# A change to a kernel

A Trainium2 kernel in raw Bass. Each change is traced through the code before it is run; then its result is given, and at the end why.

## The inputs

From the reference program:

~~~python
D_MODEL = 1024
BATCH = 1
SEQ = 512
DEPTH = 2
DEC_BATCH = 1
DEC_SEQ = 32
PAST_LEN = 1024
CHUNK = 64
N_MIXERS = 2
N_SB_LAYERS = (DEPTH + N_MIXERS - 1) // N_MIXERS
N_RW_LAYERS = DEPTH // N_MIXERS
SB_HEADS = 16
SB_HEAD_DIM = D_MODEL // SB_HEADS
Q_BLOCK = 128
RW_HEAD_DIM = 64
RW_HEADS = D_MODEL // RW_HEAD_DIM
RW_DECAY_LORA = max(32, int(round(1.8 * D_MODEL ** 0.5 / 32)) * 32)
RW_AAA_LORA = max(32, int(round(1.8 * D_MODEL ** 0.5 / 32)) * 32)
RW_MV_LORA = max(32, int(round(1.3 * D_MODEL ** 0.5 / 32)) * 32)
RW_GATE_LORA = max(32, int(round(0.6 * D_MODEL ** 0.8 / 32)) * 32)
RW_GN_EPS = 64e-5
N_MEM = 256
XA_HEADS = 4
XA_HEAD_DIM = D_MODEL // XA_HEADS
FFN_HIDDEN = ((8 * D_MODEL // 3 + 255) // 256) * 256
NORM_EPS = 1e-6
kernel_name = 'hybrid_stickbreak_rwkv7_stream'
~~~

The reference program's inputs, by name, type and shape:

~~~text
x_prompt: float32 [1, 512, 1024]
x_sample: float32 [1, 32, 1024]
mem_prompt: float32 [1, 256, 1024]
cache_sb_k: float32 [1, 1, 1024, 16, 64]
cache_sb_v: float32 [1, 1, 1024, 16, 64]
state_rwkv_wkv: float32 [1, 1, 16, 64, 64]
state_rwkv_shift: float32 [1, 1, 1024]
cache_mem_k: float32 [2, 1, 256, 4, 256]
cache_mem_v: float32 [2, 1, 256, 4, 256]
norm_mix: float32 [2, 1024]
norm_xattn: float32 [2, 1024]
norm_ffn: float32 [2, 1024]
norm_mem: float32 [2, 1024]
norm_final: float32 [1024]
sb_w_qkv: float32 [1, 1024, 3072]
sb_w_o: float32 [1, 1024, 1024]
rw_mu: float32 [1, 6, 1024]
rw_w_r: float32 [1, 1024, 1024]
rw_w_k: float32 [1, 1024, 1024]
rw_w_v: float32 [1, 1024, 1024]
rw_w_o: float32 [1, 1024, 1024]
rw_w0: float32 [1, 1024]
rw_w1: float32 [1, 1024, 64]
rw_w2: float32 [1, 64, 1024]
rw_a0: float32 [1, 1024]
rw_a1: float32 [1, 1024, 64]
rw_a2: float32 [1, 64, 1024]
rw_v0: float32 [0, 1024]
rw_v1: float32 [0, 1024, 32]
rw_v2: float32 [0, 32, 1024]
rw_g1: float32 [1, 1024, 160]
rw_g2: float32 [1, 160, 1024]
rw_k_k: float32 [1, 1024]
rw_k_a: float32 [1, 1024]
rw_r_k: float32 [1, 16, 64]
rw_lnx_w: float32 [1, 1024]
rw_lnx_b: float32 [1, 1024]
xa_w_q: float32 [2, 1024, 1024]
xa_w_kv: float32 [2, 1024, 2048]
xa_w_o: float32 [2, 1024, 1024]
ffn_w_gate_up: float32 [2, 1024, 5632]
ffn_w_down: float32 [2, 2816, 1024]
~~~

## The kernel

This version passes the check below. Parts that the changes do not touch are left out, as marked.

~~~python
from contextlib import ExitStack, contextmanager
import numpy as np
import concourse.bass as bass
from concourse import mybir
F32 = mybir.dt.float32
F32R = mybir.dt.float32r
I32 = mybir.dt.int32
BF16 = mybir.dt.bfloat16
ALU = mybir.AluOpType
ACT = mybir.ActivationFunctionType
AX_X = mybir.AxisListType.X
P = 128
D = 1024
KT = D // P
SEQ = 512
DEC = 32
T = SEQ + DEC
HALF = T // 2
PAST = 1024
NMEM = 256
HD = 64
PAIRS = D // P
XH = 4
# ... lines 24 to 29 left out
REGION = KT * T
# ... lines 31 to 35 left out
AHEAD = 2
SEMS_KEPT = 60
PRIMED = 1
# ... lines 39 to 41 left out
class Job:
    def __init__(self, n, kt, src, moving=None, parts=None, kp=P, m=lambda u: P, slot=lambda u: u,
# ... lines 44 to 47 left out
        self.bank = lambda q: 2 * q
# ... lines 49 to 62 left out
def done(c, job, u, it=0):
    return c.unit_done[u % RING], it * job.rounds + (job.base + u // RING + 1)
def out_of(c, job, u, it=0):
# ... lines 66 to 72 left out
class Parts:
    def __init__(self, c, high, low, k=KT, t=T, high_at=0):
        self.high = c.region(high, k, t, high_at, F32R)
        self.full, self.low = c.region(low, k, t), c.region(low, k, t, dtype=F32R)
class Core:
    def __init__(self, nc, ctx, ins, outs):
        self.nc, self.ctx, self.ins, self.outs = nc, ctx, ins, outs
        self.base = self.base_of(nc)
        ctx.enter_context(nc.sbuf_tensor("arena", [P, 10 * REGION], F32))
        self.views = {}
        self.ring, self.ring_r = self.aliased("weight_ring", [P, RING, UNIT_KT, P])
        self.high, self.high_r = self.aliased("weights_high", [P, 2, UNIT_KT, P])
        self.psum = ctx.enter_context(nc.psum_tensor("psum", [P, 8, 512], F32))
# ... lines 86 to 94 left out
        for sem in self.slot_emptied:
# ... lines 96 to 105 left out
    def sem(self, name, primed=False):
        self.stage_sems.append(self.nc.alloc_semaphore(f"{name}_{self.stages}"))
        if primed:
            self.nc.sync.sem_inc(self.stage_sems[-1], PRIMED)
        return self.stage_sems[-1]
# ... lines 111 to 122 left out
    def tile(self, name, shape, dtype=F32):
        return self.ctx.enter_context(self.nc.sbuf_tensor(name, shape, dtype))
# ... lines 125 to 136 left out
def take_low(c, low, full, high):
    return c.nc.vector.tensor_tensor(low, full, high.bitcast(F32), ALU.subtract)
# ... lines 139 to 155 left out
def multiply_unit(c, pe, job, it, u, x_ready=None, beside=None):
# ... lines 157 to 167 left out
        high, low = c.high_r[:, s % 2], c.ring_r[:, s]
# ... lines 169 to 191 left out
def split_unit(c, dve, job, it, u):
    s, n = u % RING, job.kt(u)
    full, low, high = c.ring[:, s, 0:n, :], c.ring_r[:, s, 0:n, :], c.high_r[:, s % 2, 0:n, :]
# ... lines 195 to 228 left out
class Split:
    def __init__(self, c, name, full, high, low):
        self.c, self.full, self.high_part, self.low_part = c, full, high, low
        self.high, self.low = c.sem(name + "_high"), c.sem(name + "_low")
# ... lines 233 to 248 left out
class Follow:
    def __init__(self, c, name, x, job, closing, gain=None, high=None, low=None):
        self.c, self.x, self.job, self.closing = c, x, job, closing
        self.gain, self.high_part, self.low_part = gain, high, low
        self.sq = [c.flat(9, T, at=i * T) for i in range(2)]
        self.total, self.inv, self.root = (c.flat(9, T, at=i * T) for i in (3, 4, 5))
        self.squared, self.totalled = c.sem(name + "_squared"), c.sem(name + "_totalled")
        self.high, self.low = c.sem(name + "_high"), c.sem(name + "_low")
        self.summed, self.meaned, self.inverted = (c.sem(name + x) for x in ("_summed", "_meaned", "_inverted"))
    def inverse(self):
        return self.inv.rearrange("p (a b) -> p a b", a=2)
    def add(self, dve, k):
        u, it = self.closing(k)
# ... lines 262 to 272 left out
    def take_low(self, dve, k):
        dve.wait_ge(self.high, k + 1)
        self.c.nc.vector.scalar_tensor_tensor(out=self.low_part[:, k, :], in0=self.x[:, k, :], scalar=self.gain[:, k:k + 1],
                                              in1=self.high_part[:, k, :].bitcast(F32), op0=ALU.mult, op1=ALU.subtract).then_inc(self.low, 1)
# ... lines 277 to 288 left out
    def take_root(self, act):
        nc, c = self.c.nc, self.c
        act.wait_ge(self.summed, 1)
        nc.scalar.activation(self.root.rearrange("p (a b) -> p a b", a=2), c.psum[:, 6:8, 0:HALF], ACT.Ln, scale=1.0 / D,
                             bias=c.eps[:, 0:1]).then_inc(self.meaned, 1)
        act.wait_ge(self.meaned, 1)
        nc.scalar.activation(self.inv, self.root, ACT.Exp, scale=-0.5).then_inc(self.inverted, 1)
class Norm:
    def __init__(self, c, name, x, gain, parts, tokens=T):
# ... lines 298 to 303 left out
        self.high, self.low = c.sem(name + "_high"), c.sem(name + "_low")
        self.meaned, self.rooted, self.inverted = (c.sem(name + x) for x in ("_meaned", "_rooted", "_inverted"))
    def inverse(self):
# ... lines 307 to 345 left out
def project(c, job, nxt, by_vector, by_scalar, beside=None, norm=None, by_pool=None, starts=None):
# ... lines 347 to 355 left out
        def _(sp):
            stream_weights(c, sp, job, nxt)
        @block.tensor
        def _(pe):
            if norm:
                norm.tensor(pe)
            multiply_units(c, pe, job, norm)
        if by_pool:
            @block.gpsimd
            def _(pool):
                by_pool(pool)
# ... lines 367 to 394 left out
def scaled_to(c, dst, norm, scale=1.0):
# ... lines 396 to 414 left out
class Selects:
    def __init__(self, c, name):
        self.nc, self.done, self.steps = c.nc, c.sem(name), 0
# ... lines 418 to 430 left out
def constants(c, rows, vectors):
    nc = c.nc
    c.ident = c.tile("ident", [P, P])
# ... lines 434 to 442 left out
        def _(act):
            rows.load(act)
        @block.sync
        def _(sp):
            vectors.load(sp, 0, 7)
        @block.gpsimd
        def _(pool):
            for t, v in ((c.ident, 1.0), (c.ones, 1.0), (c.later, -1.0)):
                sel.fill(pool, t, v)
            for i, value in enumerate((EPS, GN_EPS)):
                sel.step(pool, nc.gpsimd.memset(c.eps[:, i:i + 1], value))
            sel.keep(pool, c.ident[:], [[-1, P]], ALU.is_equal, 0, 1)
            sel.keep(pool, c.later[:], [[-1, P]], ALU.is_ge, 0, 1)
        @block.vector
        def _(dve):
            dve.wait_ge(sel.done, sel.steps)
            nc.vector.tensor_copy(c.ident_bf[:], c.ident[:]).then_inc(cast, 1)
            nc.vector.tensor_scalar(c.later_r[:], c.later[:], HD ** 0.5, None, ALU.mult).then_inc(cast, 1)
            nc.vector.tensor_scalar(c.neg_ones_r[:], c.ones[:], -HD ** 0.5, None, ALU.mult).then_inc(cast, 1)
            nc.vector.tensor_scalar(c.barred[:], c.later[:], float(2 ** 100), None, ALU.mult).then_inc(cast, 1)
            dve.wait_ge(cast, 4)
# ... lines 464 to 493 left out
class Vectors:
    def __init__(self, c):
        self.c = c
        self.stack = [c.flat(5, P), c.flat(5, P, at=P)[0:56, :]]
        self.landed, self.turned, self.copied = c.nc.alloc_semaphore("vectors_landed"), c.sem("vectors_turned"), c.sem("vectors_copied")
# ... lines 499 to 511 left out
    def turn(self, pe, bank):
        c = self.c
        pe.wait_ge(self.landed, 16 * len(self.loads))
        c.nc.tensor.transpose(c.psum[:, bank, 0:P], self.stack[0], c.ident[:])
        c.nc.tensor.transpose(c.psum[:, bank, P:P + 56], self.stack[1], c.ident[0:56, 0:56]).then_inc(self.turned, 1)
    def copy(self, dve, bank):
        dve.wait_ge(self.turned, 1)
        self.c.nc.vector.tensor_copy(self.c.columns[:], self.c.psum[:, bank, 0:P + 56]).then_inc(self.copied, 1)
class Rows:
    def __init__(self, c, sources, stage, x, junk, stats, diag, inv, high, low):
        self.c, self.sources, self.stage, self.x, self.junk = c, sources, stage, x, junk
        self.total, self.root, self.inv_rows = (stats[:, 8 * i:8 * i + len(sources)] for i in range(3))
        self.diag, self.inv, self.high_part, self.low_part = diag, inv, high, low
        self.landed = [c.nc.alloc_semaphore(f"x_rows_landed{m}") for m in range(len(sources))]
        self.turned, self.copied, self.high, self.low = (c.sem("x_" + n) for n in ("turned", "copied", "high", "low"))
        self.squared, self.rooted, self.inverted, self.spread, self.summed, self.ready = (
            c.sem("x_" + n) for n in ("squared", "rooted", "inverted", "diagonal", "inverse_spread", "inverse_ready"))
        self.fills = [(m, k) for m in range(len(sources)) for k in (0, 4)]
    def inverse(self):
# ... lines 531 to 534 left out
    def bank(self, i):
        return self.c.psum[:, 2 + i % 6, :]
    def turn(self, pe, i):
# ... lines 538 to 545 left out
    def copy(self, dve, i):
        m, k = self.fills[i]
        w = self.sources[m].shape[0]
        dve.wait_ge(self.turned, i + 1)
        self.c.nc.vector.tensor_copy(self.x[:, k:k + 4, m * P:m * P + w],
                                     self.bank(i).rearrange("p (j t) -> p j t", j=4)[:, :, 0:w]).then_inc(self.copied, 1)
# ... lines 552 to 560 left out
    def take_low(self, dve, gain, k):
        dve.wait_ge(self.high, k + 1)
        self.c.nc.vector.scalar_tensor_tensor(out=self.low_part[:, k, :], in0=self.x[:, k, :], scalar=gain[:, k:k + 1],
                                              in1=self.high_part[:, k, :].bitcast(F32), op0=ALU.mult, op1=ALU.subtract).then_inc(self.low, 1)
# ... lines 565 to 567 left out
        nc.scalar.activation(self.root, self.total, ACT.Ln, scale=1.0 / D, bias=self.c.eps[:, 0:1]).then_inc(self.rooted, 1)
        act.wait_ge(self.rooted, 1)
        nc.scalar.activation(self.inv_rows, self.root, ACT.Exp, scale=-0.5).then_inc(self.inverted, 1)
# ... lines 571 to 595 left out
def project_qkv(c, job, nxt, x_rows, vectors, qkv, k_rows, v_rows, k_new, v_new, by_pool, past_loads, k_stored, v_stored):
# ... lines 597 to 599 left out
    rows_turned, rows_copied, cleared = c.sem("qkv_rows_turned"), c.sem("qkv_rows_copied"), c.sem("new_rows_cleared")
# ... lines 601 to 603 left out
    def bank(f):
        return c.psum[:, 6 + f % 2, :]
    nc.scalar.preload_act_table_set("natural_log_exp_and_others")
    with c.stage() as block:
# ... lines 608 to 618 left out
        def _(pe):
            def turn(f):
# ... lines 621 to 642 left out
        def _(pool):
            nc.gpsimd.memset(x_rows.total[:, KEY_TILES:], 0.0).then_inc(cleared, 1)
            pool.wait_ge(cleared, 1)
            nc.gpsimd.memset(v_new, 0.0).then_inc(cleared, 1)
            x_rows.make_diagonals(pool)
            by_pool(pool)
# ... lines 649 to 691 left out
class Past:
    def __init__(self, c, k_at, v_at):
        self.c = c
        self.k, self.v = ([t.rearrange("p (t n) -> p t n", t=PAST_TILES) for t in at] for at in (k_at, v_at))
        self.k_landed, self.v_landed = ([c.nc.alloc_semaphore(f"past_{x}_landed{i}") for i in range(2)] for x in "kv")
# ... lines 697 to 702 left out
def stick_breaking(c, q, k, v_rows, v_new, past, o, spaces, v_stored, nxt):
# ... lines 704 to 706 left out
    def part(n, dtypes=(F32,)):
# ... lines 708 to 728 left out
    heads = [slice(0, HD), slice(HD, P)]
# ... lines 730 to 733 left out
    scored = {x: c.sem("scored_" + x) for x in ("x", "y", "s")}
# ... lines 735 to 738 left out
    o_done, o_copied, so_done, so_copied = c.sem("o_done"), c.sem("o_copied"), c.sem("sample_o_done"), c.sem("sample_o_copied")
    with c.stage() as block:
# ... lines 741 to 751 left out
        def _(pool):
            nc.gpsimd.memset(q_new, 0.0).then_inc(cleared, 1)
            pool.wait_ge(cleared, 1)
            for h, r in enumerate(heads):
                nc.gpsimd.tensor_copy(q_new[r, :, h * DEC:(h + 1) * DEC], q[r, :, SEQ:T]).then_inc(queries_padded, 1)
        @block.tensor
        def _(pe):
            mm = nc.tensor.matmul
# ... lines 760 to 941 left out
        def _(act):
            def exp(u, p):
                act.wait_ge(capped[u], p + 1)
                nc.scalar.activation(es[p % 2][u], es[p % 2][u], ACT.Exp, scale=HD ** -0.5).then_inc(exp_taken[u], 1)
# ... lines 946 to 992 left out
class Memory:
    def __init__(self, c, name, source, gain, rows, junk, stats, high, low):
        self.c, self.source, self.gain, self.rows, self.junk = c, source, gain, rows, junk
        self.total, self.root, self.inv = (stats[:, 2 * i:2 * i + 2] for i in range(3))
        self.high_part, self.low_part = high, low
        self.landed, self.squared, self.rooted, self.inverted, self.scaled, self.turned, self.high, self.low = (
            c.sem(name + x) for x in ("_landed", "_squared", "_rooted", "_inverted", "_scaled", "_turned", "_high", "_low"))
# ... lines 1000 to 1009 left out
        nc.scalar.activation(self.root, self.total, ACT.Ln, scale=1.0 / D, bias=self.c.eps[:, 0:1]).then_inc(self.rooted, 1)
        act.wait_ge(self.rooted, 1)
        nc.scalar.activation(self.inv, self.root, ACT.Exp, scale=-0.5).then_inc(self.inverted, 1)
# ... lines 1013 to 1015 left out
    def tile(self, k):
        return self.c.psum[:, 6 + k // 2 % 2, (k % 2) * NMEM:(k % 2 + 1) * NMEM]
    def turn(self, pe, g):
# ... lines 1019 to 1030 left out
    def take_low(self, dve, g):
        dve.wait_ge(self.high, 2 * g + 2)
        for k in (2 * g, 2 * g + 1):
            self.c.nc.vector.scalar_tensor_tensor(out=self.low_part[:, k, :], in0=self.tile(k), scalar=self.gain[:, k:k + 1],
                                                  in1=self.high_part[:, k, :].bitcast(F32), op0=ALU.mult, op1=ALU.subtract).then_inc(self.low, 1)
def mix_and_query(c, name, layer, o, kv, xq, nxt, mem, norm, kv_out, kv_rows, q_out, cached, s_kt, stored, split=None):
# ... lines 1037 to 1039 left out
    cached_landed, rows_turned, rows_copied = c.sem(name + "_cached_landed"), c.sem(name + "_rows_turned"), c.sem(name + "_rows_copied")
    cached_turned, cached_copied = c.sem(name + "_cached_turned"), c.sem(name + "_cached_copied")
    MT = NMEM // P
    with c.stage() as block:
        @block.sync
        def _(sp):
            stream_weights(c, sp, o, xq)
            stream_weights(c, sp, xq, kv)
            stream_weights(c, sp, kv, nxt)
        @block.tensor
        def _(pe):
            def turn_rows(i):
                pe.wait_ge(*out_of(c, kv, 4 * i + 3))
                if i == 0:
                    pe.wait_ge(cached_copied, 4)
                else:
                    pe.wait_ge(rows_copied, MT * i)
# ... lines 1057 to 1087 left out
        def _(pool):
            norm.pool(pool)
        @block.vector
        def _(dve):
            if split:
                split.vector(dve)
            for u in range(o.per):
# ... lines 1095 to 1101 left out
                if 2 <= u <= 5:
                    mem.take_low(dve, u - 2)
            norm.take_low(dve, KT - 1)
            for u in range(xq.per):
                dve.wait_ge(*done(c, xq, u))
                if u + AHEAD < xq.per:
                    split_unit(c, dve, xq, 0, u + AHEAD)
                else:
                    split_unit(c, dve, kv, 0, u + AHEAD - xq.per)
                if u == 0:
                    dve.wait_ge(norm.inverted, 1)
                nc.vector.scalar_tensor_tensor(out=halves(q_out[:, u:u + 1, :]), in0=psum_of(c, xq, u), scalar=(D // XH) ** -0.5,
                                               in1=norm.inverse(), op0=ALU.mult, op1=ALU.mult).then_inc(c.slot_emptied[xq.slot(u)], 1)
            for u in range(kv.per - AHEAD):
                dve.wait_ge(*done(c, kv, u))
                split_unit(c, dve, kv, 0, u + AHEAD)
        @block.scalar
        def _(act):
            def copy_rows(i):
                for m in range(MT):
                    act.wait_ge(rows_turned, MT * i + m + 1)
                    nc.scalar.copy(kv_rows[:, m, 4 * i * P:4 * (i + 1) * P], c.psum[:, 6 + m, :]).then_inc(rows_copied, 1)
# ... lines 1124 to 1137 left out
            for g in range(4):
                act.wait_ge(cached_turned, g + 1)
                nc.scalar.copy(s_kt[:, 2 * g:2 * g + 2, :], c.psum[:, 6 + g % 2, :].rearrange("p (j n) -> p j n", j=2)).then_inc(cached_copied, 1)
            for u in range(kv.per):
                act.wait_ge(*done(c, kv, u))
                nc.scalar.copy(kv_out[:, u, :], psum_of(c, kv, u)).then_inc(c.slot_emptied[kv.slot(u)], 1)
                if u in (7, 11, 15):
                    copy_rows(u // 4 - 1)
            copy_rows(3)
            act.wait_ge(rows_copied, 4 * MT)
            for i, out in enumerate(("prompt_mem_k", "prompt_mem_v")):
                act.dma_start(c.outs[out][layer, 0].rearrange("(m p) h d -> p m (h d)", p=P), kv_rows[:, :, i * D:(i + 1) * D]).then_inc(stored, 16)
def cross_attention(c, name, q, kv, kv_rows, s_kt, s_v, o, scratch, rows_stored, nxt):
    nc = c.nc
# ... lines 1152 to 1157 stand in the diff
        for w in spaces:
            if w[2] >= n:
                ap = c.flat(w[0], n, at=w[1])
                w[1] += n
# ... lines 1162 to 1299 stand in the diff
        job.begin(c)
    silu_taken, multiplied, high, low, scaled = (c.sem(name + x) for x in (
        "_silu_taken", "_multiplied", "_hidden_high", "_hidden_low", "_scaled"))
    down.ready = {0: (low, 8), 1: (low, 15), 2: (low, FT)}
    def two(ap):
        return ap.rearrange("p (a b) -> p a b", a=2)
    def gate(it, i):
        nc.vector.wait_ge(*done(c, up, 2 * i, it))
        nc.vector.tensor_tensor(two(gated[:, i, :]), c.psum[:, 4 * i:4 * i + 2, 0:HALF], norm.inverse(),
                                ALU.mult).then_inc(c.slot_emptied[2 * i], 1)
    def multiply(it, i):
        full, tile_high, tile_low = (t[:, bass.ds(it * 2 + i, 1), :] for t in (hidden.full, hidden.high, hidden.low))
        nc.vector.wait_ge(*done(c, up, 2 * i + 1, it))
        nc.vector.tensor_tensor(halves(full), c.psum[:, 4 * i + 2:4 * i + 4, 0:HALF], norm.inverse(),
# ... lines 1314 to 1320 left out
        take_low(c, tile_low, full, tile_high).then_inc(low, 1)
    with c.stage() as block:
        @block.sync
        def _(sp):
            stream_weights(c, sp, o, up)
            stream_weights(c, sp, up, down)
            stream_weights(c, sp, down, nxt)
        @block.tensor
        def _(pe):
# ... lines 1330 to 1339 left out
            with pe.Fori(1, up.iters) as it:
                for u in range(RING):
                    multiply_unit(c, pe, up, it, u)
            with pe.Fori(0, down.iters) as it:
# ... lines 1344 to 1347 left out
        def _(pool):
            norm.pool(pool)
            tail.pool(pool)
# ... lines 1351 to 1365 left out
        def _(dve):
# ... lines 1367 to 1376 left out
            dve.wait_ge(norm.inverted, 1)
# ... lines 1378 to 1403 left out
            dve.wait_ge(tail.inverted, 1)
            for k in range(KT):
                nc.vector.scalar_tensor_tensor(out=out[:, k, :], in0=tail.x[:, k, :], scalar=tail.gain[:, k:k + 1], in1=tail.inv,
                                               op0=ALU.mult, op1=ALU.mult).then_inc(scaled, 1)
            dve.wait_ge(scaled, KT)
class Mix:
    def __init__(self, c, name, h, xx, m, parts):
        self.c, self.h, self.xx, self.m, self.parts = c, h, xx, m, parts
        self.mixed, self.high, self.low = c.sem(name + "_mixed"), c.sem(name + "_high"), c.sem(name + "_low")
# ... lines 1413 to 1419 left out
    def take_low(self, dve, k):
        dve.wait_ge(self.high, k + 1)
        take_low(self.c, self.parts.low[:, k, :], self.parts.full[:, k, :], self.parts.high[:, k, :]).then_inc(self.low, 1)
def time_mix(c, r, k, v, h, xx, mixed, parts, A, B, R, K, V, bonus, gate_low):
# ... lines 1424 to 1442 left out
    lanes = [slice(0, HD), slice(HD, P)]
# ... lines 1444 to 1449 left out
    with c.stage() as block:
# ... lines 1451 to 1539 left out
        def _(dve):
# ... lines 1541 to 1591 left out
            def keys(p):
# ... lines 1593 to 1617 left out
            def weigh(p):
                dve.wait_ge(s["bonus_summed"], p + 1)
                dve.wait_ge(*out_of(c, v, p))
                dve.wait_ge(s["a_done"], p + 1)
                nc.vector.tensor_tensor(halves(bonus[:, p:p + 1, :]), c.psum[:, 6:8, 0:HALF], halves(V[:, p:p + 1, :]), ALU.mult).then_inc(s["bonus_done"], 1)
# ... lines 1623 to 1720 left out
class Quad:
    def __init__(self, take, q):
# ... lines 1723 to 1733 left out
        self.turned, self.x = take(L), take(L)
        self.w, self.u = take(L), take(L)
        self.state, self.faded = [take(L), take(L)], take(L)
def wkv(c, spaces, A, B, R, K, V, y, stored):
    nc = c.nc
    chunks = 1 + SEQ // L
    last = chunks - 1
# ... lines 1741 to 1767 left out
    def bank(q, b, n=L):
        return c.psum[:, 4 * q + b, 0:4 * n].rearrange("p (j n) -> p j n", j=4)
# ... lines 1770 to 1776 left out
    wide = c.flat(1, 6 * REGION).rearrange("p (r n) -> p r n", r=6)
# ... lines 1778 to 1784 left out
    with c.stage() as block:
        @block.sync
        def _(sp):
            sp.dma_start(rows_in.rearrange("i k (h j) -> i k h j", h=2), state_in).then_inc(landed, 16)
            for g in range(2):
                sp.wait_ge(final_copied, 2 * g + 2)
                sp.dma_start(state_out[g], rows_out[g].rearrange("i k (h j) -> i k h j", h=2)).then_inc(stored, 16)
# ... lines 1792 to 1938 left out
        def _(pe):
            mm, tr = nc.tensor.matmul, nc.tensor.transpose
# ... lines 1941 to 1946 left out
            def turn(dst, src):
                return four(dst, src, lambda j: c.ident64)
# ... lines 1949 to 1952 left out
            for i in range(chunks):
# ... lines 1954 to 1960 left out
                def scores(dst, lhs, z):
# ... lines 1962 to 2076 left out
class GroupNorm:
    def __init__(self, c, y, bonus, gate_low, gate_w, parts):
# ... lines 2079 to 2081 left out
        self.high, self.low = c.sem("gn_high"), c.sem("gn_low")
# ... lines 2083 to 2121 left out
    def bias(self, act, p):
# ... lines 2123 to 2130 left out
        nc.scalar.activation(inv, inv, ACT.Exp, scale=-0.5).then_inc(self.inverted, 1)
# ... lines 2132 to 2134 left out
    def scale(self, dve, p):
# ... lines 2136 to 2145 left out
    def take_low(self, dve, p):
        dve.wait_ge(self.high, p + 1)
        take_low(self.c, self.parts.low[:, p, :], self.parts.full[:, p, :], self.parts.high[:, p, :]).then_inc(self.low, 1)
def gate_and_query(c, name, layer, o, kv, xq, nxt, gn, mem, norm, kv_out, kv_rows, q_out, cached, s_kt, stored, states_stored):
# ... lines 2150 to 2152 left out
    cached_landed, rows_turned, rows_copied = c.sem(name + "_cached_landed"), c.sem(name + "_rows_turned"), c.sem(name + "_rows_copied")
    cached_turned, cached_copied = c.sem(name + "_cached_turned"), c.sem(name + "_cached_copied")
    MT = NMEM // P
    with c.stage() as block:
        @block.sync
        def _(sp):
            mem.load(sp)
            gn.load(sp)
            for u in range(RING):
                load_unit(c, sp, kv, 0, u)
            stream_weights(c, sp, kv, o)
            stream_weights(c, sp, o, xq)
            stream_weights(c, sp, xq, nxt)
# ... lines 2166 to 2221 left out
        def _(pool):
            norm.pool(pool)
        @block.vector
        def _(dve):
# ... lines 2226 to 2250 left out
            for u in range(xq.per):
# ... lines 2252 to 2254 left out
                if u == 0:
                    dve.wait_ge(norm.inverted, 1)
                nc.vector.scalar_tensor_tensor(out=halves(q_out[:, u:u + 1, :]), in0=psum_of(c, xq, u), scalar=(D // XH) ** -0.5,
                                               in1=norm.inverse(), op0=ALU.mult, op1=ALU.mult).then_inc(c.slot_emptied[xq.slot(u)], 1)
        @block.scalar
        def _(act):
            def keep(j):
                act.wait_ge(*done(c, kv, j))
                nc.scalar.copy(kv_out[:, j, :], psum_of(c, kv, j)).then_inc(c.slot_emptied[kv.slot(j)], 1)
            def copy_rows(i):
                for m in range(MT):
                    act.wait_ge(rows_turned, MT * i + m + 1)
                    nc.scalar.copy(kv_rows[:, m, 4 * i * P:4 * (i + 1) * P], c.psum[:, 6 + m, :]).then_inc(rows_copied, 1)
# ... lines 2268 to 2294 left out
            act.wait_ge(rows_copied, 4 * MT)
            for i, out in enumerate(("prompt_mem_k", "prompt_mem_v")):
                act.dma_start(c.outs[out][layer, 0].rearrange("(m p) h d -> p m (h d)", p=P), kv_rows[:, :, i * D:(i + 1) * D]).then_inc(stored, 16)
# ... lines 2298 to 2302 left out
            for g in range(4):
                act.wait_ge(cached_turned, g + 1)
                nc.scalar.copy(s_kt[:, 2 * g:2 * g + 2, :], c.psum[:, 6 + g % 2, :].rearrange("p (j n) -> p j n", j=2)).then_inc(cached_copied, 1)
def store_rows(c, name, x, stage, groups):
    nc = c.nc
    turned, copied, stored = c.sem(name + "_turned"), c.sem(name + "_copied"), c.sem(name + "_stored")
    steps = [(g, k) for g in range(len(groups)) for k in range(0, KT, 4)]
    with c.stage() as block:
        @block.tensor
        def _(pe):
            for i, (g, k) in enumerate(steps):
                t0, n, _ = groups[g]
                if i >= 4:
                    pe.wait_ge(copied, i - 3)
                for j in range(4):
                    last = nc.tensor.transpose(c.psum[0:n, i % 4, j * P:(j + 1) * P], x[:, k + j, t0:t0 + n], c.ident[:])
                last.then_inc(turned, 1)
        @block.vector
        def _(dve):
            for i, (g, k) in enumerate(steps):
                n = groups[g][1]
                dve.wait_ge(turned, i + 1)
                nc.vector.tensor_copy(stage[0:n, g, k * P:(k + 4) * P], c.psum[0:n, i % 4, :]).then_inc(copied, 1)
        @block.sync
        def _(sp):
            for g, (_, n, out) in enumerate(groups):
                sp.wait_ge(copied, 2 * g + 2)
                sp.dma_start(out, stage[0:n, g, :]).then_inc(stored, 16)
            sp.wait_ge(stored, 16 * len(groups))
def build(nc, ins, outs):
    with ExitStack() as ctx:
        c = Core(nc, ctx, ins, outs)
        x, h = c.region(0), c.region(1)
        h_parts, o_parts = Parts(c, 8, 1), Parts(c, 5, 1)
        xo_parts = Parts(c, 5, 2)
        xq_parts = [(c.region(2, dtype=F32R), c.region(r, dtype=F32R)) for r in (7, 5)]
        mem_parts = [[c.region(r, t=NMEM, at=i * KT * NMEM, dtype=F32R) for i in range(2)] for r in (8, 5)]
        ff_high, ff_low = c.region(8, dtype=F32R), c.region(1, dtype=F32R)
        qkv = c.region(2, k=3 * KT)
        xqs = [c.region(5), c.region(1)]
        hidden = Parts(c, 5, 2, k=FT)
# ... lines 2344 to 2350 stand in the diff
        w_qkv = ins["sb_w_qkv"][0]
        def square_job(w, high, low):
            return Job(KT, KT, columns(w), parts=lambda u: (high, low), per=KT, slot=lambda u: u % 3)
        def kv_job(layer):
            return Job(2 * KT, KT, columns(ins["xa_w_kv"][layer]), parts=lambda u: mem_parts[layer], tokens=NMEM,
                       per=2 * KT, slot=lambda u: u % (3 - layer))
        def up_job(layer):
            w = ins["ffn_w_gate_up"][layer].rearrange("(k p) m -> p k m", p=P)
            return Job(2 * FT, KT, lambda it, u: w[:, :, bass.ds(it * (2 * P) + (u // 2) * P + (u % 2) * FF, P)],
                       parts=lambda u: (ff_high, ff_low))
        def down_job(layer):
            w = ins["ffn_w_down"][layer].rearrange("(k p) m -> p k m", p=P)
            cuts = [0, 8, 15, FT]
            def part(u):
                return tuple(t[:, cuts[u % 3]:cuts[u % 3 + 1], :] for t in (hidden.high, hidden.low))
            return Job(3 * KT, lambda u: cuts[u % 3 + 1] - cuts[u % 3],
                       lambda it, u: w[:, cuts[u % 3]:cuts[u % 3 + 1], bass.ds(it * (4 * P) + (u // 3) * P, P)],
                       parts=part, slot=lambda u: u // 3, opens=lambda u: u % 3 == 0,
                       closes=lambda u: u % 3 == 2, per=3 * RING)
        qkv_job = Job(3 * KT, KT, lambda it, u: w_qkv.rearrange("(k p) m -> p k m", p=P)[:, :, (u * P + D) % (3 * D):(u * P + D) % (3 * D) + P],
# ... lines 2371 to 2375 left out
        for layer in range(DEPTH):
            layer_jobs.append(dict(
                kv=kv_job(layer), xq=square_job(ins["xa_w_q"][layer], *xq_parts[layer]),
                xo=square_job(ins["xa_w_o"][layer], xo_parts.high, xo_parts.low), up=up_job(layer), down=down_job(layer)))
        gate_low = c.flat(9, 2 * T).rearrange("p (k t) -> p k t", k=2)
        x_rows = Rows(c, [ins["x_prompt"][0].rearrange("(m p) d -> m p d", p=P)[m] for m in range(SEQ // P)] + [ins["x_sample"][0]],
                      c.flat(2, 5 * D).rearrange("p (m d) -> p m d", m=5), x, c.flat(9, D), c.flat(9, 24, at=D),
                      c.flat(9, 5 * P, at=D + 32).rearrange("p (m t) -> p m t", m=5), c.flat(9, T, at=2 * D), h_parts.high, h_parts.low)
        vectors = Vectors(c)
        constants(c, x_rows, vectors)
        layer_jobs[1]["kv"].bank = lambda q: q
# ... lines 2387 to 2392 left out
        def attend_memory(layer, o_job, split, nxt, gain, gn=None):
            jobs = layer_jobs[layer]
            n = f"xa{layer}"
            s_k, s_v = (ins[name][layer, 0].rearrange("m h d -> m (h d)") for name in ("cache_mem_k", "cache_mem_v"))
            mem = Memory(c, n + "_mem", ins["mem_prompt"][0], c.vec["norm_mem"][:, layer * KT:], mem_rows, junk, mem_stats, *mem_parts[layer])
            norm = Follow(c, n + "_norm", x, o_job, last_of, c.vec["norm_xattn"][:, layer * KT:], *xq_parts[layer])
            cached = [(s_k, s_rows[layer][0]), (s_v, s_rows[layer][1])]
            kv, rows, xq = kvs[layer], kv_rows[layer], xqs[layer]
# ... lines 2401 to 2445 left out
def kernel(**inputs):
# ... lines 2447 to 2452 left out
    for name in _INS:
        a = _np.ascontiguousarray(inputs[name])
        arrays[f"in_{name}_dram"] = a
        ins[name] = nc.dram_tensor(f"in_{name}_dram", a.shape, _mybir.dt.from_np(a.dtype), kind="ExternalInput").ap()
    for name, shape in _OUTS:
        outs[name] = nc.dram_tensor(f"out_{name}_dram", shape, _mybir.dt.float32, kind="ExternalOutput").ap()
# ... lines 2459 to 2461 left out
~~~

## The check

Each version is built for the chip and then run in the instruction-level simulator with its race detector on. The run must end, and the outputs must be finite and agree with the reference within bounds. A version can fail by a data race, a semaphore race, a deadlock, NaN or inf, wrong values, a read of memory that it has not written, or a refusal by the build. The simulator fills memory that was never written with NaN and refuses most reads of bytes that still belong to an earlier tile. The race detector takes semaphore waits and drains, with what follows from them, as order. Queue order serves between TensorE's matmuls and transposes, except in the row-tile case below; on another engine it does not order a compute instruction's write after an earlier compute instruction's read, whatever the distance. It also counts as data races, when nothing orders them, two engines on one PSUM bank and 32-partition quadrant, reads included; two matmuls from different row tiles of one tiling mode into one bank and quadrant; and two Pool instructions in which different Q7 cores both read or both write the same 16 partitions, the cores being counted from each operand's start partition. A wait on an engine's compute instruction covers its earlier compute instructions. Most reads of SBUF or PSUM bytes last written under another tensor's name are refused, padding included.

## Change 1, to the kernel above

~~~diff
--- before.py
+++ after.py
@@ -1152,6 +1152,7 @@
     nxt.begin(c)
     MT = NMEM // P
     QT = SEQ // P
+    SETS = 3
     spaces = [list(w) for w in scratch]
     def part(*shape):
         n = int(np.prod(shape))
@@ -1162,138 +1163,187 @@
                 w[2] -= n
                 return ap if len(shape) == 1 else ap.rearrange("p (a b) -> p a b", a=shape[0])
         raise AssertionError("no space")
-    class Head:
-        def __init__(self, g):
-            self.q, self.v, self.s_v = part(2, T), part(MT, 2 * P), part(MT, 2 * P)
-            self.prob, self.prob_s = part(QT, NMEM), part(NMEM)[0:DEC, :]
-            self.prob_t, self.prob_ts = part(MT, SEQ), part(MT, DEC)
-            self.neg_max, self.total, self.inverse = part(QT + 1), part(QT + 1), part(QT + 1)
-            bank = [c.psum[:, 4 * g + b, :] for b in range(4)]
-            self.z = c.psum[:, 4 * g:4 * g + 2, :].rearrange("p b (i n) -> p (b i) n", i=2)
-            self.wide = bank[0:2]
-            self.z_s = bank[2][0:DEC, 0:NMEM]
-            self.turned_s, self.o_s = bank[3][:, 0:MT * DEC], bank[3][:, MT * DEC:MT * DEC + 2 * DEC]
-            self.sems = {}
-            for x in ("q_staged", "v_staged", "s_v_staged", "scored", "maxed", "maxed_s", "exped", "exped_s", "inverted",
-                      "scaled", "turned", "copied", "turned_s", "copied_s", "o_taken", "o_s_taken"):
-                self.sems[x] = c.sem(f"{name}_{x}{g}")
-            for x in ("scored_s", "weighed", "weighed_s", "o_copied", "o_s_copied"):
-                self.sems[x] = c.sem(f"{name}_{x}{g}", primed=True)
-    heads = [Head(g) for g in range(2)]
-    def tile(t, it, g, e):
-        return t[:, bass.ds(it * 4 + (2 * g + e), 1), 0:SEQ].rearrange("p o t -> p (o t)")
-    def tiles_s(t, it, g):
-        return t[:, bass.ds(it * 4 + 2 * g, 2), SEQ:T]
-    def out_s(hd):
-        return hd.o_s.rearrange("p (e t) -> p e t", e=2)
-    def s(x, g):
-        return heads[g].sems[x]
+    prob, prob_t = [part(QT, NMEM) for _ in range(SETS)], [part(MT, SEQ) for _ in range(SETS)]
+    neg_max, total, inverse = (part(XH, QT) for _ in range(3))
+    prob_s, prob_ts, rows_s = part(NMEM), part(MT, P), part(NMEM)
+    stats_s = part(3)
+    neg_max_s, total_s, inverse_s = (stats_s[:, i:i + 1] for i in range(3))
+    lanes = [slice(g * DEC, (g + 1) * DEC) for g in range(XH)]
+    scored, maxed, exped, inverted, scaled, turned, first_copied, second_copied, weighed, o_high, o_low = (c.sem(f"{name}_{x}") for x in (
+        "scored", "maxed", "exped", "inverted", "scaled", "turned", "first_copied", "second_copied", "weighed", "o_high", "o_low"))
+    scored_s, maxed_s, exped_s, inverted_s, scaled_s, turned_s, copied_s, weighed_s, rows_s_copied, o_s_turned, o_s_high, o_s_low = (
+        c.sem(f"{name}_{x}_sample") for x in (
+            "scored", "maxed", "exped", "inverted", "scaled", "turned", "copied", "weighed", "rows_copied", "o_turned", "o_high", "o_low"))
+    def bank(g, b):
+        return c.psum[:, 2 * (g % SETS) + b, :]
+    def scores(g):
+        return c.psum[:, 2 * (g % SETS):2 * (g % SETS) + 2, :].rearrange("p b (i n) -> p (b i) n", i=2)
+    def sample_tiles(t, e):
+        return t[:, e::2, SEQ:T]
+    def sample_out(e):
+        return c.psum[:, 6, e * P:(e + 1) * P].rearrange("p (g t) -> p g t", g=XH)
     with c.stage() as block:
         @block.sync
         def _(sp):
             sp.wait_ge(rows_stored, 32)
-        @block.gpsimd
-        def _(pool):
-            with pool.Fori(0, XH // 2) as it:
-                for g, hd in enumerate(heads):
-                    pool.wait_ge(s("scored_s", g), it + PRIMED)
-                    nc.gpsimd.tensor_copy(hd.q, q[:, bass.ds(it * 4 + 2 * g, 2), :]).then_inc(s("q_staged", g), 1)
-                for g, hd in enumerate(heads):
-                    pool.wait_ge(s("weighed", g), it * 2 + PRIMED)
-                    nc.gpsimd.tensor_copy(hd.v, kv_rows[:, :, bass.ds(it * 4 * P + (D + 2 * g * P), 2 * P)]).then_inc(s("v_staged", g), 1)
-                    pool.wait_ge(s("weighed_s", g), it + PRIMED)
-                    nc.gpsimd.tensor_copy(hd.s_v, s_v[:, :, bass.ds(it * 4 * P + 2 * g * P, 2 * P)]).then_inc(s("s_v_staged", g), 1)
         @block.tensor
         def _(pe):
-            with pe.Fori(0, XH // 2) as it:
-                def keys(t, g, kk):
-                    return t[:, bass.ds(it * 4 + (2 * g + kk), 1), :].rearrange("p o n -> p (o n)")
-                for g, hd in enumerate(heads):
-                    pe.wait_ge(s("q_staged", g), it + 1)
-                    pe.wait_ge(s("o_copied", g), it * 2 + PRIMED)
+            mm, tr = nc.tensor.matmul, nc.tensor.transpose
+            def score(g):
+                if g >= SETS:
+                    pe.wait_ge(o_low, 2 * (g - SETS) + 2)
+                for i in range(QT):
+                    for kk in range(2):
+                        last = mm(scores(g)[:, i, :], q[:, 2 * g + kk, i * P:(i + 1) * P], kv[:, 2 * g + kk, :],
+                                  start=kk == 0 and i % 2 == 0, stop=kk == 1, skip_group_check=True)
+                    if i % 2:
+                        last.then_inc(scored, 1)
+            def score_sample():
+                for kk in range(2):
+                    for g, r in enumerate(lanes):
+                        last = mm(c.psum[r, 6, 0:NMEM], q[:, 2 * g + kk, SEQ:T], s_kt[:, 2 * g + kk, :], start=kk == 0, stop=kk == 1,
+                                  skip_group_check=True)
+                last.then_inc(scored_s, 1)
+            def turn(g):
+                pe.wait_ge(scaled, QT * (g + 1))
+                for m in range(MT):
                     for i in range(QT):
-                        for kk in range(2):
-                            last = nc.tensor.matmul(hd.z[:, i, :], hd.q[:, kk, i * P:(i + 1) * P], keys(kv, g, kk),
-                                                    start=kk == 0 and i % 2 == 0, stop=kk == 1, skip_group_check=True)
-                    last.then_inc(s("scored", g), 1)
-                    for kk in range(2):
-                        last = nc.tensor.matmul(hd.z_s, hd.q[:, kk, SEQ:T], keys(s_kt, g, kk), start=kk == 0, stop=kk == 1)
-                    last.then_inc(s("scored_s", g), 1)
-                for g, hd in enumerate(heads):
-                    pe.wait_ge(s("o_s_copied", g), it + PRIMED)
-                    pe.wait_ge(s("scaled", g), it * (QT + 1) + QT + 1)
+                        last = tr(bank(g, m)[:, i * P:(i + 1) * P], prob[g % SETS][:, i, m * P:(m + 1) * P], c.ident[:])
+                    last.then_inc(turned, 1)
+            def turn_sample():
+                pe.wait_ge(scaled_s, 1)
+                for m in range(MT):
+                    last = tr(c.psum[:, 6, m * P:(m + 1) * P], prob_s[:, m * P:(m + 1) * P], c.ident[:])
+                last.then_inc(turned_s, 1)
+            def weigh(g):
+                pe.wait_ge(first_copied, g + 1)
+                pe.wait_ge(second_copied, g + 1)
+                for e in range(2):
                     for m in range(MT):
-                        for i in range(QT):
-                            last = nc.tensor.transpose(hd.wide[m][:, i * P:(i + 1) * P], hd.prob[:, i, m * P:(m + 1) * P], c.ident[:])
-                        last.then_inc(s("turned", g), 1)
-                    for m in range(MT):
-                        last = nc.tensor.transpose(hd.turned_s[:, m * DEC:(m + 1) * DEC], hd.prob_s[:, m * P:(m + 1) * P], c.ident[0:DEC, 0:DEC])
-                    last.then_inc(s("turned_s", g), 1)
-                for g, hd in enumerate(heads):
-                    pe.wait_ge(s("copied", g), it * 2 + 2)
-                    pe.wait_ge(s("v_staged", g), it + 1)
-                    for e in range(2):
-                        for m in range(MT):
-                            last = nc.tensor.matmul(hd.wide[e], hd.v[:, m, e * P:(e + 1) * P], hd.prob_t[:, m, :],
-                                                    start=m == 0, stop=m == MT - 1)
-                        last.then_inc(s("weighed", g), 1)
-                    pe.wait_ge(s("copied_s", g), it + 1)
-                    pe.wait_ge(s("s_v_staged", g), it + 1)
-                    for e in range(2):
-                        for m in range(MT):
-                            last = nc.tensor.matmul(hd.o_s[:, e * DEC:(e + 1) * DEC], hd.s_v[:, m, e * P:(e + 1) * P], hd.prob_ts[:, m, :],
-                                                    start=m == 0 and e == 0, stop=m == MT - 1, skip_group_check=True)
-                    last.then_inc(s("weighed_s", g), 1)
+                        last = mm(bank(g, e), kv_rows[:, m, D + (2 * g + e) * P:D + (2 * g + e + 1) * P], prob_t[g % SETS][:, m, :],
+                                  start=m == 0, stop=m == MT - 1)
+                    last.then_inc(weighed, 1)
+            def weigh_sample():
+                pe.wait_ge(copied_s, 1)
+                for m in range(MT):
+                    for g, r in enumerate(lanes):
+                        last = mm(c.psum[r, 7, 0:NMEM], prob_ts[:, m, r], s_v[:, m, 2 * g * P:2 * (g + 1) * P], start=m == 0, stop=m == MT - 1,
+                                  skip_group_check=True)
+                last.then_inc(weighed_s, 1)
+            def turn_out_sample():
+                pe.wait_ge(rows_s_copied, 1)
+                for e in range(2):
+                    last = tr(c.psum[:, 6, e * P:(e + 1) * P], rows_s[:, e * P:(e + 1) * P], c.ident[:])
+                last.then_inc(o_s_turned, 1)
+            score(0)
+            score(1)
+            score_sample()
+            score(2)
+            turn(0)
+            turn(1)
+            weigh(0)
+            turn_sample()
+            weigh(1)
+            score(3)
+            turn(2)
+            weigh_sample()
+            weigh(2)
+            turn_out_sample()
+            turn(3)
+            weigh(3)
         @block.vector
         def _(dve):
-            for u in range(AHEAD):
-                split_unit(c, dve, nxt, 0, u)
-            with dve.Fori(0, XH // 2) as it:
-                for g, hd in enumerate(heads):
-                    dve.wait_ge(s("scored", g), it + 1)
-                    nc.vector.tensor_reduce(hd.neg_max[:, 0:QT], hd.z, AX_X, ALU.max, negate=True).then_inc(s("maxed", g), 1)
-                    dve.wait_ge(s("scored_s", g), it + 1 + PRIMED)
-                    nc.vector.tensor_reduce(hd.neg_max[0:DEC, QT:QT + 1], hd.z_s, AX_X, ALU.max, negate=True).then_inc(s("maxed_s", g), 1)
-                for g, hd in enumerate(heads):
-                    dve.wait_ge(s("exped", g), it * QT + QT)
-                    nc.vector.reciprocal(hd.inverse[:, 0:QT], hd.total[:, 0:QT]).then_inc(s("inverted", g), 1)
-                    dve.wait_ge(s("exped_s", g), it + 1)
-                    nc.vector.reciprocal(hd.inverse[0:DEC, QT:QT + 1], hd.total[0:DEC, QT:QT + 1]).then_inc(s("inverted", g), 1)
-                    dve.wait_ge(s("inverted", g), it * 2 + 2)
-                    for i in range(QT):
-                        nc.vector.tensor_scalar(hd.prob[:, i, :], hd.prob[:, i, :], hd.inverse[:, i:i + 1], None, ALU.mult).then_inc(s("scaled", g), 1)
-                    nc.vector.tensor_scalar(hd.prob_s, hd.prob_s, hd.inverse[0:DEC, QT:QT + 1], None, ALU.mult).then_inc(s("scaled", g), 1)
-                for g, hd in enumerate(heads):
-                    dve.wait_ge(s("turned", g), it * 2 + 1)
-                    nc.vector.tensor_copy(hd.prob_t[:, 0, :], hd.wide[0]).then_inc(s("copied", g), 1)
-                for g, hd in enumerate(heads):
-                    for e in range(2):
-                        dve.wait_ge(s("o_taken", g), it * 2 + e + 1)
-                        take_low(c, tile(o.low, it, g, e), hd.wide[e], tile(o.high, it, g, e)).then_inc(s("o_copied", g), 1)
-                    dve.wait_ge(s("o_s_taken", g), it + 1)
-                    take_low(c, tiles_s(o.low, it, g), out_s(hd), tiles_s(o.high, it, g)).then_inc(s("o_s_copied", g), 1)
+            def peak(g, h):
+                dve.wait_ge(scored, 2 * g + h + 1)
+                nc.vector.tensor_reduce(neg_max[:, g, 2 * h:2 * h + 2], scores(g)[:, 2 * h:2 * h + 2, :], AX_X, ALU.max, negate=True).then_inc(maxed, 1)
+            def scale(g):
+                dve.wait_ge(exped, QT * (g + 1))
+                nc.vector.reciprocal(inverse[:, g, :], total[:, g, :]).then_inc(inverted, 1)
+                dve.wait_ge(inverted, g + 1)
+                for i in range(QT):
+                    nc.vector.tensor_scalar(prob[g % SETS][:, i, :], prob[g % SETS][:, i, :], inverse[:, g, i:i + 1], None, ALU.mult).then_inc(scaled, 1)
+            def peak_sample():
+                dve.wait_ge(scored_s, 1)
+                nc.vector.tensor_reduce(neg_max_s, c.psum[:, 6, 0:NMEM], AX_X, ALU.max, negate=True).then_inc(maxed_s, 1)
+            def scale_sample():
+                dve.wait_ge(exped_s, 1)
+                nc.vector.reciprocal(inverse_s, total_s).then_inc(inverted_s, 1)
+                dve.wait_ge(inverted_s, 1)
+                nc.vector.tensor_scalar(prob_s, prob_s, inverse_s, None, ALU.mult).then_inc(scaled_s, 1)
+            def copy_first(g):
+                dve.wait_ge(turned, MT * g + 1)
+                nc.vector.tensor_copy(prob_t[g % SETS][:, 0, :], bank(g, 0)).then_inc(first_copied, 1)
+            def take_out(g, e):
+                dve.wait_ge(o_high, 2 * g + e + 1)
+                take_low(c, o.low[:, 2 * g + e, 0:SEQ], bank(g, e), o.high[:, 2 * g + e, 0:SEQ]).then_inc(o_low, 1)
+            peak(0, 0)
+            peak(0, 1)
+            split_unit(c, dve, nxt, 0, 0)
+            peak(1, 0)
+            peak(1, 1)
+            scale(0)
+            peak_sample()
+            peak(2, 0)
+            scale(1)
+            peak(2, 1)
+            copy_first(0)
+            copy_first(1)
+            scale_sample()
+            split_unit(c, dve, nxt, 0, 1)
+            scale(2)
+            take_out(0, 0)
+            take_out(0, 1)
+            take_out(1, 0)
+            take_out(1, 1)
+            peak(3, 0)
+            peak(3, 1)
+            copy_first(2)
+            dve.wait_ge(weighed_s, 1)
+            nc.vector.tensor_copy(rows_s, c.psum[:, 7, 0:NMEM]).then_inc(rows_s_copied, 1)
+            scale(3)
+            take_out(2, 0)
+            take_out(2, 1)
+            for e in range(2):
+                dve.wait_ge(o_s_high, 2)
+                take_low(c, sample_tiles(o.low, e), sample_out(e), sample_tiles(o.high, e)).then_inc(o_s_low, 1)
+            copy_first(3)
+            take_out(3, 0)
+            take_out(3, 1)
         @block.scalar
         def _(act):
-            with act.Fori(0, XH // 2) as it:
-                for g, hd in enumerate(heads):
-                    act.wait_ge(s("maxed", g), it + 1)
-                    for i in range(QT):
-                        nc.scalar.activation(hd.prob[:, i, :], hd.z[:, i, :], ACT.Exp, bias=hd.neg_max[:, i:i + 1],
-                                             accum_out=hd.total[:, i:i + 1]).then_inc(s("exped", g), 1)
-                    act.wait_ge(s("maxed_s", g), it + 1)
-                    nc.scalar.activation(hd.prob_s, hd.z_s, ACT.Exp, bias=hd.neg_max[0:DEC, QT:QT + 1],
-                                         accum_out=hd.total[0:DEC, QT:QT + 1]).then_inc(s("exped_s", g), 1)
-                for g, hd in enumerate(heads):
-                    act.wait_ge(s("turned", g), it * 2 + 2)
-                    nc.scalar.copy(hd.prob_t[:, 1, :], hd.wide[1]).then_inc(s("copied", g), 1)
-                    act.wait_ge(s("turned_s", g), it + 1)
-                    nc.scalar.copy(hd.prob_ts, hd.turned_s.rearrange("p (m t) -> p m t", m=MT)).then_inc(s("copied_s", g), 1)
-                for g, hd in enumerate(heads):
-                    for e in range(2):
-                        act.wait_ge(s("weighed", g), it * 2 + e + 1 + PRIMED)
-                        nc.scalar.activation(tile(o.high, it, g, e), hd.wide[e], ACT.Copy).then_inc(s("o_taken", g), 1)
-                    act.wait_ge(s("weighed_s", g), it + 1 + PRIMED)
-                    nc.scalar.activation(tiles_s(o.high, it, g), out_s(hd), ACT.Copy).then_inc(s("o_s_taken", g), 1)
+            def exp(g):
+                for i in range(QT):
+                    act.wait_ge(maxed, 2 * g + i // 2 + 1)
+                    nc.scalar.activation(prob[g % SETS][:, i, :], scores(g)[:, i, :], ACT.Exp, bias=neg_max[:, g, i:i + 1],
+                                         accum_out=total[:, g, i:i + 1]).then_inc(exped, 1)
+            def exp_sample():
+                act.wait_ge(maxed_s, 1)
+                nc.scalar.activation(prob_s, c.psum[:, 6, 0:NMEM], ACT.Exp, bias=neg_max_s, accum_out=total_s).then_inc(exped_s, 1)
+            def copy_second(g):
+                act.wait_ge(turned, MT * g + 2)
+                nc.scalar.copy(prob_t[g % SETS][:, 1, :], bank(g, 1)).then_inc(second_copied, 1)
+            def take_out(g):
+                for e in range(2):
+                    act.wait_ge(weighed, 2 * g + e + 1)
+                    nc.scalar.activation(o.high[:, 2 * g + e, 0:SEQ], bank(g, e), ACT.Copy).then_inc(o_high, 1)
+            exp(0)
+            exp(1)
+            exp_sample()
+            copy_second(0)
+            copy_second(1)
+            exp(2)
+            take_out(0)
+            act.wait_ge(turned_s, 1)
+            nc.scalar.copy(prob_ts, c.psum[:, 6, 0:NMEM].rearrange("p (m t) -> p m t", m=MT)).then_inc(copied_s, 1)
+            take_out(1)
+            exp(3)
+            copy_second(2)
+            take_out(2)
+            act.wait_ge(o_s_turned, 1)
+            for e in range(2):
+                nc.scalar.activation(sample_tiles(o.high, e), sample_out(e), ACT.Copy).then_inc(o_s_high, 1)
+            copy_second(3)
+            take_out(3)
 def feed_forward(c, name, o, up, down, nxt, norm, tail, hidden, gated, out):
     nc = c.nc
     for job in (up, down) + ((nxt,) if nxt else ()):
@@ -2344,7 +2394,7 @@
         kvs = [c.region(r, k=2 * KT, t=NMEM) for r in (3, 7)]
         kv_rows = [c.region(r, k=2, t=2 * D) for r in (4, 8)]
         s_rows = [[c.region(r, k=2, t=D, at=i * 2 * D) for i in range(2)] for r in (1, 3)]
-        scratch = [[(7, 0, 3 * REGION)], [(4, 0, REGION), (9, 0, REGION), (6, 0, 2 * D)]]
+        scratch = [[(7, 0, 2 * REGION)], [(4, 0, REGION), (9, 0, REGION), (6, 0, 2 * D)]]
         mem_rows, s_kt = c.region(6, k=2, t=D), c.region(6, t=NMEM, at=2 * D)
         junk, mem_stats = c.flat(9, D, at=6 * T), c.flat(9, 6, at=6 * T + D)
         gated = c.region(9, k=2, at=6 * T)
~~~

### Trace

1. Hunks in order.
 - Hunk 1: adds `SETS = 3`.
 - Hunk 2: drops `Head`, the Pool staging block and all `Fori` loops. Four heads are unrolled over three bank pairs (0-1, 2-3, 4-5). The sample tokens of all four heads are stacked on partitions, 32 per head, in bank 6 (scores, transposes, output) and bank 7 (weighed rows). There are 24 unprimed semaphores, and o.high and o.low are written per tile.
 - Hunk 3: scratch for layer 0 shrinks from 3 to 2 REGION at region 7.

2. Space. REGION = 8·544 = 4352 floats. prob is 3·4·256 = 3072 and prob_t is 3·2·512 = 3072. The three stats are 16 each, 48 in all. prob_s is 256, prob_ts 256, rows_s 256, stats_s 3. The total is 6963 floats. Layer 0 has 8704, so it fits. Layer 1 has spaces of 4352, 4352 and 2048. Three probs (1024 each) leave 1280 in region 4, and the first prob_t (1024) leaves 256. The other two prob_t go to region 9 (2304 left). The stats 16·3 leave 208 in region 4, prob_s goes to region 9 (2048), prob_ts (1792), rows_s (1536), and stats_s (3) goes to region 4. No assertion fires. `part(3)` and `part(NMEM)` return flat `[P, n]`, so `stats_s[:, i:i+1]` is valid. `part(XH, QT)` gives `[P, 4, 4]`.

3. Do layer 0's inputs overlap scratch in regions 7-8? kvs[0] is region 3, 16·256 = 4096 floats. kv_rows[0] is region 4, xqs[0] region 5, s_rows[0] region 1 and s_kt region 6. xo_parts high is region 5, low region 2. So o.high for layer 0 shares region 5 with q (if `c.region(5)` is q and `Parts(c, 5, 2)` is o). s_rows[0] in region 1 is s_v, at 2048..4095 of region 1. o.low in region 2 is clear of kv_rows (4). In layer 1, q is region 1, kv region 7, kv_rows region 8, s_v region 3, o.high region 5, o.low region 2, scratch 4, 9 and 6 (s_kt at 6 from 2048). All are disjoint there.

4. Layer 0: does writing o.high over q harm a later score? Tile 2g+e of o.high sits on tile 2g+e of q. ACT `take_out(0)` writes tiles 0 and 1, columns 0:512, after weighed, which follows score(0) in PE order. Heads 2 and 3 touch their own tiles only. The sample write `t[:, e::2, SEQ:T]` covers all tiles' sample columns after `o_s_turned`, and `score_sample` precedes that by far on PE. Weighed and o_s_turned waits cover earlier PE instructions. This closes, including the case where the old code staged q first.

5. q is now read by matmul under its view; `c.region(...)` views share the mechanism used elsewhere. Are the matmul operands legal? The old loops multiplied `hd.q` (F32 `part`) by `kv`. Now q, also F32, is used directly, and `kv_rows` directly instead of a staged copy. Both are plain F32 regions.

6. PE score groups. Two i share a bank (0:256 and 256:512). `start=kk == 0 and i % 2 == 0`: i=0 kk=0 clears the bank; i=1 kk=0 finds clear bits and overwrites, then accumulates. This is the same form as the removed code. `scored` rises at i=1 and i=3, two per head.
 Race: `peak(g,0)` reads bank 2g after scored 2g+1, while PE writes bank 2g+1. `peak(g, h)` reads `scores(g)[:, 2h:2h+2]`, bank h only, so the banks are apart.

7. ACT `exp(g)` reads bank i//2 after maxed 2g+i//2+1. DVE `peak(g,1)` may then read bank 1 while ACT reads bank 0, which are different banks. Maxed 2g+1 comes from peak(g,0), and DVE is in order. For a later head, maxed 2g+1 covers all earlier ones.

8. Sample scores, `c.psum[r, 6, 0:NMEM]` at partitions 0, 32, 64, 96. lhsT is `q[:, 2g+kk, SEQ:T]`, K=128 and M=32. These are column tiles in separate quadrants with one row tile spanning all rows. start at kk=0 clears bank 6 in that quadrant only, so the interleaved order kk outer, g inner is sound. `last.then_inc` at kk=1, g=3 covers the earlier matmuls in order. Is start partition 96 allowed for a PE output? The Trainium skill's TensorE page lists 0/32/64/96 for tile positions. Good.

9. `weigh_sample`: out `c.psum[r, 7, 0:NMEM]`, lhsT `prob_ts[:, m, r]` is 128×32, rhs `s_v[:, m, 512-byte-free slice 2gP:2(g+1)P]` is 128×256. prob_ts column r of block m holds prob_s^T, whose free index is g·32+t. That is head g's probabilities for memory m·128+p, times s_v's head g columns. Correct. Bank 7 was last used by whom? Banks 6 and 7 belonged to the second head in the old form; now nxt's weight split uses no PSUM.

10. `turn_sample` transposes prob_s, as two 128×128 blocks, into bank 6. It waits `scaled_s ≥ 1`. Scaled_s follows exped_s (ACT's read of bank 6) and peak_sample (DVE read, earlier on DVE). ACT copies after turned_s. `turn_out_sample` writes bank 6 after rows_s_copied, which follows weighed_s, copied_s and ACT's read. ACT reads sample_out(e) after o_s_turned. DVE `take_low` waits `o_s_high ≥ 2`, so both ACT reads are done. Clear.
 `sample_out(e)` is `[p, g, t]`; rows_s transposed gives bank 6 column g·32+t, partition d within half e. `t[:, e::2, SEQ:T]` is `[P, 4, 32]`, tile 2g+e. Correct.

11. Bank reuse in `turn(g)`: waits `scaled ≥ 4(g+1)`, covering exped 4(g+1), so ACT has read both banks, and DVE's peaks are earlier. turn(0), m=0, rises turned to 1; `copy_first(0)` reads bank 0 while PE writes bank 1. `copy_second` waits 2. Turned MT·g+1 for g=2 is 5: turns 0 and 1 give 4. Right, and g=3 gives 7 and 8.
 `weigh(g)` waits both copies. e=0 writes bank 0, ACT copies out on weighed 2g+1 while PE writes bank 1. DVE take_out waits o_high 2g+e+1. While DVE reads bank(g,0), ACT reads bank(g,1). Clear.
 `score(3)` waits o_low ≥ 2: take_outs (0,0) and (0,1). ACT's reads of banks 0-1 precede through o_high. prob[0] is rewritten by exp(3) after turn(0) read it; maxed 7 follows scored 7 on PE, past turn(0). prob_t[0] is rewritten by copy_first(3) after turned 7, past weigh(0).

12. Order of `scaled` and the sums: scale(0), scale(1), scale(2), scale(3) in DVE order; inverted g+1. `peak` order 0,1,2,3 matches maxed indices even with scale interleaved. Exp order 0,1,2,3. o_low order (0,0)...(3,1) matches.

13. Deadlock trace.
 - PE: scores 0, 1, sample, 2; turn(0) needs scale(0), which needs exp(0).
 - DVE: peaks 0, 1, scale(0); peak_sample, peak(2,0); scale(1) needs exp(1); peak(2,1); copy_first(0), copy_first(1) need turn(0), turn(1), whose scales are issued. scale_sample needs exp_sample, which ACT issues before copy_second(0).
 - PE weigh(0) needs both copies. turn_sample needs scaled_s: DVE next. weigh(1) needs the second copies. score(3) needs take_out(0,·) on DVE after scale(2), which needs exp(2): ACT runs it after copy_second(1). ACT take_out(0), then turned_s, copy prob_ts, take_out(1) after weigh(1). DVE take_out(1,·), then peak(3,·) needs score(3).
 - PE turn(2) needs scaled 12. weigh_sample needs copied_s. weigh(2) needs copy_first(2) on DVE and copy_second(2), which ACT reaches after exp(3), needing peak(3,·).
 - DVE then waits weighed_s, copies rows; scale(3); take_out(2) after weigh(2), which ACT copies. PE turn_out_sample needs rows_s_copied. DVE waits o_s_high 2; ACT reaches it after take_out(2). turn(3) needs scale(3), weigh(3) needs both copies. No cycle appears.

14. `prob_ts` write: out `[P, 2, 128]` from bank 6 `(m t)`, 256 columns: shapes agree. rows_s is an ordinary `[128, 256]`.

15. Same-engine hazards. DVE reciprocal then wait inverted: closed. `neg_max` tiles are distinct per g. In-place `tensor_scalar` on prob follows exped. exp_sample writes total_s, closed by exped_s. Does exp(3) overwrite prob[0] after DVE's scaling of it? It follows maxed 7, after scale(0) on DVE.

16. Removed waits. `split_unit(nxt, 0, 0)` and `(…, 1)` are still both issued, first and second in order. Its lines on high slots are partly left out; unit 1 now comes later but within the stage. The loads into the weight ring are not touched here. Does `split_unit` wait on ACT work or a load issued by the previous stage? Both were in DVE order before too, and no instruction in this stage supplies them.

17. ACT table: Exp and Copy only. Semaphore count falls from 42 to 24. First readers of banks 6 and 7 follow this stage's matmuls. Does shrinking layer 0's scratch expose region 9? No. Is anyone storing kv_rows while scratch overwrites? Layer 0 scratch is 7-8 and layer 1's 4, 9, 6; kv_rows in 4 and 8 respectively are only read. mem_rows in region 6 (0..2047) gets none of the parts under first-fit.

18. Fresh suspicion: s_v must have landed and s_kt been written before PE reads. These come from the earlier stage, whose closing code is unprinted; the old PE also read `s_kt` directly. s_v was formerly read by Pool, without a DMA wait in this stage, so its arrival was equally settled earlier.

19. Weighing. Every bank handover, semaphore count and space sum closes. The riskiest new access is the output written to region 5 over q in layer 0, closed by `act.wait_ge(weighed, 2 * g + e + 1)` with per-head tiles. The next is the four column quadrants in bank 6, closed by per-quadrant bit clearing. The remaining risk lies in unseen stage boundaries. The forecast is a pass.

Verdict before the run: it passes the check (chance of passing: 84 in 100).

### Result

The version passed the check. It also gave the right result on a Trainium2 chip.

## Why change 1 passed

A near version failed with a data race:

~~~text
PsumBankConflict: PSUM bank conflict (core 0): DVE READ(psum) and the earlier Activation READ(psum) both use PSUM bank 6, partitions 0-31, and nothing orders them: the earlier instruction is Activation instruction #324 and engine DVE is only synchronized with Activation instructions through #323.
Prior Instruction I-6023 : ACT Activation out=[dt.float32r@words_21760_4352_r_59_set+1056:[[4352, 128], [1088, 4], [1, 32]]] in=[dt.float32@psum_set+3200:[[4096, 128], [1, 128]], 0, 1, 0] func=ActivationFunctionType.Copy  update:S[xa0_o_high_sample_4]++1
[cut]
~~~

From that version to this one:

~~~diff
--- before.py
+++ after.py
@@ -1305,5 +1305,5 @@
             take_out(2, 1)
             for e in range(2):
-                dve.wait_ge(o_s_high, e + 1)
+                dve.wait_ge(o_s_high, 2)
                 take_low(c, sample_tiles(o.low, e), sample_out(e), sample_tiles(o.high, e)).then_inc(o_s_low, 1)
             copy_first(3)
~~~

The sample output is where this could most easily have broken. Both halves, `sample_out(0)` and `sample_out(1)`, lie in PSUM bank 6, at columns 0-127 and 128-255, across all four quadrants. ScalarE copies each half to `o.high`, and VectorE then reads the same half in `take_low`. The PSUM page gives the rule: no two engines may access one bank and 32-partition quadrant at once, and disjoint columns or two reads do not excuse it. The check applies the same rule.

`dve.wait_ge(o_s_high, 2)` holds both VectorE reads until both ScalarE reads have finished. The near version waited for `e + 1`. Its first `take_low` could then start after one increment, while the second ScalarE copy was still reading. The message shows this: the ScalarE input is `psum_set+3200`, which is 6·512 + 128, so it is the `e = 1` copy. VectorE was synchronized only through #323, and the copy is #324. The VectorE read is likely the `e = 0` one.

Per-`e` counting is sound in `take_out(g, e)`, because `bank(g, 0)` and `bank(g, 1)` are different banks. The removed code took both sample halves in one activation and waited for it in `dve.wait_ge(s("o_s_taken", g), it + 1)`.

The trace in hindsight. The forecast was right. Step 10 decided the place where the near version broke, with "`take_low` waits `o_s_high ≥ 2`, so both ACT reads are done", though step 19 ranked other accesses as riskiest.

False steps:
- Step 1, "24 unprimed semaphores", and step 17, "from 42 to 24": the lists hold 11 + 12 = 23. The 42 is correct.
- Step 9, "512-byte-free slice": `2 * g * P:2 * (g + 1) * P` is 256 fp32 columns, 1024 bytes.

The spaces recount to 6963 floats and fit.

Steps 16 and 18 rested on left-out lines, and step 5 partly on the builder's naming of views. The pass settles for the check that the weight splits, the arrival of `s_v` and `s_kt`, and the direct reads of `q` and `kv_rows` raise no fault. The right result on the chip was also reported.

To carry over. When one operation is split into pieces that share a PSUM bank and quadrant, and the first engine does not wait for the second between them, check that the second engine waits for the first engine's last access to that bank, not only for the piece it will read itself. A per-piece count alone is enough only where the pieces lie in different banks or quadrants.
